# A change to a kernel

A Trainium2 kernel in Tile. Each change is traced through the code before it is run; then its result is given, and at the end why.

## The inputs

From the reference program:

~~~python
D_MODEL = 1024
BATCH = 1
SEQ = 512
DEPTH = 2
CTX_LEN = 256
GRID_W = 64
ROPE_THETA = 10000.0
NORM_EPS = 1e-6
QBLOCK = 128
HEAD_DIM = 64
GROUP_W = D_MODEL // 4
MIX_W = 4 * GROUP_W
A_HEADS = GROUP_W // HEAD_DIM
A_KV_HEADS = A_HEADS // 2
SSM_HEAD_DIM = 64
SSM_HEADS = GROUP_W // SSM_HEAD_DIM
SSM_STATE = 128
SSM_GROUPS = 2
SSM_CONV = 3
SSM_CHUNK = 64
SSM_CONV_CH = GROUP_W + 2 * SSM_GROUPS * SSM_STATE
C_HEADS = GROUP_W // HEAD_DIM
C_KV_HEADS = C_HEADS // 2
WINDOW = 128
MLA_HEADS = 4
MLA_V_DIM = GROUP_W // MLA_HEADS
MLA_NOPE = 64
MLA_ROPE = 32
MLA_Q_RANK = 192
MLA_KV_RANK = 128
D_FF = 2816
FFN_CONV = 3
A_COLS = (A_HEADS + 2 * A_KV_HEADS) * HEAD_DIM
B_COLS = GROUP_W + SSM_CONV_CH + 2 * SSM_HEADS
C_COLS = (C_HEADS + 2 * C_KV_HEADS) * HEAD_DIM
D_COLS = MLA_Q_RANK + MLA_KV_RANK + MLA_ROPE
IN_COLS = A_COLS + B_COLS + C_COLS + D_COLS
IN_SPLITS = [A_COLS, A_COLS + B_COLS, A_COLS + B_COLS + C_COLS]
~~~

The reference program's inputs, by name, type and shape:

~~~text
x: float32 [1, 512, 1024]
c: float32 [1, 1024]
ctx: float32 [1, 256, 1024]
c_ctx: float32 [1024]
norm1_w: float32 [2, 1024]
w_mod: float32 [2, 1024, 6144]
b_mod: float32 [2, 6144]
w_in: float32 [2, 1024, 2408]
attn_q_norm: float32 [2, 64]
attn_k_norm: float32 [2, 64]
ssm_conv_w: float32 [2, 768, 3]
ssm_conv_b: float32 [2, 768]
ssm_dt_bias: float32 [2, 2, 4]
ssm_a_log: float32 [2, 2, 4]
ssm_d: float32 [2, 4]
ssm_norm_w: float32 [2, 256]
win_sink: float32 [2, 4]
mla_q_norm: float32 [2, 192]
mla_w_uq: float32 [2, 192, 384]
mla_kv_norm: float32 [2, 128]
mla_w_ukv: float32 [2, 128, 512]
w_out: float32 [2, 1024, 1024]
norm2_w: float32 [2, 1024]
ffn_w_up: float32 [2, 1024, 5632]
ffn_conv_w: float32 [2, 2816, 3]
ffn_conv_b: float32 [2, 2816]
ffn_w_down: float32 [2, 2816, 1024]
final_norm_w: float32 [1024]
~~~

## The kernel

This version passes the check below. Parts that the changes do not touch are left out, as marked.

~~~python
from contextlib import ExitStack
import numpy as np
import concourse.bass as bass
import concourse.tile as tile
from concourse import mybir
from concourse._compat import with_exitstack
F32 = mybir.dt.float32
F32R = mybir.dt.float32r
BF16 = mybir.dt.bfloat16
I32 = mybir.dt.int32
AF = mybir.ActivationFunctionType
ALU = mybir.AluOpType
AX = mybir.AxisListType
D = 1024
SEQ = 512
CTX = 256
TOK = SEQ + CTX
DEPTH = 2
KD = D // 128
D_FF = 2816
NJ = D_FF // 128
HD = 64
GRID_W = 64
THETA = 10000.0
EPS = 1e-6
NEG = -1e30
QS = HD ** -0.5
DS = 96 ** -0.5
GRP = 2
LOOK = 2
N_S3 = 40
N_W8 = 6
N_RAW = 3
LAT = slice(0, SEQ)
CT = slice(SEQ, TOK)
SEG = [LAT, CT]
SEGW = [SEQ, CTX]
PARTS = [
    ("n1", 8), ("n2", 8), ("bmod", 48), ("qn", 1), ("kn", 1), ("scw", 18), ("scb", 6), ("snw", 2),
    ("sd", 2), ("mqn", 2), ("mkn", 1), ("fcw", 66), ("fcb", 22), ("sink", 4), ("dtb", 8), ("alog", 8),
]
POFF = {}
_o = 0
for _n, _w in PARTS:
    POFF[_n] = (_o, _w)
    _o += _w
NPAR = _o
CONSTS = [("cosA", 512), ("sinA", 512), ("cosM", 512), ("sinM", 512), ("ident", 128), ("uf", 128), ("ub", 128),
          ("negf", 128), ("negb", 128), ("ones", 128), ("bones", 128), ("sel", 2), ("fnw", 8)]
COFF = {}
_o = 0
for _n, _w in CONSTS:
    COFF[_n] = (_o, _w)
    _o += _w
NCON = _o
SWAP16 = [(i + 16) % 32 for i in range(32)]
SWAP8 = [(i // 16) * 16 + (i + 8) % 16 for i in range(32)]
T_AQ, T_AK, T_CQ, T_CK, T_Z, T_X, T_B, T_C, T_DQ, T_DX, T_DKV = 0, 2, 3, 5, 6, 8, 10, 12, 14, 15, 16
NT_IN = 17
@with_exitstack
def trunk(ctx: ExitStack, tc: tile.TileContext, a, out):
    nc = tc.nc
    pe, act, dve, pool = nc.tensor, nc.scalar, nc.vector, nc.gpsimd
    P1 = ctx.enter_context(tc.tile_pool(name="keep", bufs=1))
    PW = ctx.enter_context(tc.tile_pool(name="work", bufs=2))
    PX = ctx.enter_context(tc.tile_pool(name="spill", bufs=1, space=bass.MemoryType.DRAM))
    xd = PX.tile([128, KD, TOK], F32, name="xd")
    PS = ctx.enter_context(tc.tile_pool(name="ps", bufs=2, space=bass.MemoryType.PSUM))
    def b2(name):
        return PS.tile([128, 1024], F32, tag="b2", name=name, bufs=2)
    def b1(name):
        return PS.tile([128, 512], F32, tag="b1", name=name, bufs=4)
    def acc(name, segs):
        return [b1(name)[:, 0:SEGW[s]] for s in segs]
    def acc2(name, segs):
        t = b2(name)
        return [t[:, SEG[s]] for s in segs]
    def s3(name, dt=F32, shape=(TOK,)):
        n = int(np.prod(shape))
        t = PW.tile([128, TOK], dt, tag="s3", name=name, bufs=N_S3)[:, :n]
        if len(shape) == 2:
            t = t.rearrange("p (a b) -> p a b", b=shape[1])
        elif len(shape) == 3:
            t = t.rearrange("p (a b c) -> p a b c", b=shape[1], c=shape[2])
        return t
    def w8(name, shape=(2, 1024), dt=F32R):
        n = int(np.prod(shape))
        t = PW.tile([128, 2048], dt, tag="w8", name=name, bufs=N_W8)[:, :n]
        if len(shape) == 2:
            t = t.rearrange("p (a b) -> p a b", b=shape[1])
        elif len(shape) == 3:
            t = t.rearrange("p (a b c) -> p a b c", b=shape[1], c=shape[2])
        return t
    def raw_tile(shape=(1024,)):
        return PW.tile([128, *shape], F32, tag="raw", name="raw", bufs=N_RAW)
    def tiny(name, w=48):
        return PW.tile([128, 48], F32, tag="tiny", name=name, bufs=32)[:, :w]
    def mm(out, lhsT, rhs, start, stop, **kw):
        pe.matmul(out, lhsT, rhs, start=start, stop=stop, **kw)
    def split(hi, lo, src):
        act.copy(hi, src)
        dve.tensor_tensor(lo, src, hi.bitcast(F32), op=ALU.subtract)
    def psplit(hi, lo, src):
        act.copy(hi, src)
        pool.tensor_tensor(lo, src, hi.bitcast(F32), op=ALU.subtract)
    def run(*streams):
        live = [[g, w, 0.0] for g, w in streams]
        while live:
            s = min(live, key=lambda e: e[2])
            try:
                next(s[0])
                s[2] += 1.0 / s[1]
            except StopIteration:
                live.remove(s)
    def chain(*gens):
        for g in gens:
            yield from g
    x = []
    def get_x(src, sl=slice(0, TOK)):
        x.clear()
        for m in range(KD):
            x.append(s3(f"x{m}"))
            nc.scalar.dma_start(x[m][:, sl], src[:, m, sl])
    cT = P1.tile([128, KD, 2], F32, tag="cT", name="cT")
    nc.sync.dma_start(cT, a["cT"])
    con = P1.tile([128, NCON], F32, tag="con", name="con")
    par = [P1.tile([128, NPAR], F32, tag=f"par{l}", name=f"par{l}") for l in range(DEPTH)]
    nc.scalar.dma_start(par[0], a["par"][0])
    nc.scalar.dma_start(con, a["con"])
    get_x(a["xT"])
    nc.scalar.dma_start(par[1], a["par"][1])
    cb = P1.tile([128, 3, 128], BF16, tag="cb", name="cb")
    nc.scalar.dma_start(cb, a["cb"])
    def C(n):
        o, w = COFF[n]
        return con[:, o:o + w]
    def par_at(l, n, i=0, w=1):
        o, _ = POFF[n]
        return par[l][:, o + i:o + i + w]
    ident, ones, bones = C("ident"), C("ones"), C("bones")
    cact = P1.tile([128, KD, 32], F32, tag="cact", name="cact")
    dve.memset(cact, 0.0)
    act.activation(cact[:, :, 0:2], cT, AF.Silu)
    mod = [P1.tile([128, 2, 48], F32, tag=f"mod{l}", name=f"mod{l}") for l in range(DEPTH)]
    def mod_chunks(l, chs):
        for ch in chs:
            pb = b2("psm")
            ps, pt = pb[:, 0:512], pb[:, 512:520]
            for q in range(2):
                wm = w8("wm", (4, 512), F32)
                nc.sync.dma_start(wm, a["wmod"][l, ch, q])
                for g in range(4):
                    mm(ps[32 * g:32 * g + 32, :], cact[:, 4 * q + g, :], wm[:, g, :], q == 0, q == 1,
                       tile_position=(0, 32 * g))
                yield
            row = s3("mrow", F32, (512,))
            act.copy(row, ps)
            for i in range(4):
                mm(pt[:, 2 * i:2 * i + 2], row[:, 128 * i:128 * i + 128], C("sel"), True, True)
            dve.tensor_tensor(
                mod[l][:, :, 4 * ch:4 * ch + 4], pt[:, 0:8].rearrange("p (i t) -> p t i", t=2),
                par_at(l, "bmod", 4 * ch, 4).unsqueeze(1).to_broadcast([128, 2, 4]), op=ALU.add)
            yield
    def load_w(src, n=KD * 128):
        raw = raw_tile()[:, :n]
        nc.sync.dma_start(raw, src)
        hl = w8("hl")
        split(hl[:, 0, :n], hl[:, 1, :n], raw)
        return hl
    def rstd_cols(ps, n, w):
        v, y, t = tiny("nv", w), tiny("ny", w), tiny("nt", w)
        dve.tensor_scalar(v, ps[:, :w], 1.0 / n, EPS, op0=ALU.mult, op1=ALU.add)
        dve.tensor_scalar(t.bitcast(I32), v.bitcast(I32), 1, None, op0=ALU.logical_shift_right)
        dve.tensor_scalar(y.bitcast(I32), t.bitcast(I32), -1.0, float(0x5F3759DF), op0=ALU.mult, op1=ALU.add)
        for _ in range(3):
            dve.scalar_tensor_tensor(t, y, -0.5, v, op0=ALU.mult, op1=ALU.mult)
            dve.tensor_tensor(t, t, y, op=ALU.mult)
            dve.scalar_tensor_tensor(y, t, 1.5, y, op0=ALU.add, op1=ALU.mult)
        return y
    def bcast(cols, segs, tiles, heads=1):
        for s, ps in zip(segs, tiles):
            for i in range(SEGW[s] // 128):
                for e in range(heads):
                    j = (SEG[s].start // 128 + i) * heads + e
                    n = 128 // heads
                    src, dst = cols[:, j:j + 1].to_broadcast([128, n]), ps[n * e:n * e + n, 128 * i:128 * i + 128]
                    if heads == 1:
                        pe.transpose(dst, src, ident)
                    else:
                        mm(dst, src, ident, True, True, tile_position=(0, n * e))
        return tiles
    def tok_sums(ps, sqs, segs, rhs, w=1):
        for s in segs:
            for j in range(SEG[s].start // 128, SEG[s].stop // 128):
                for i, (sq, r) in enumerate(sqs):
                    mm(ps[:, w * j:w * j + w], sq[:r, 128 * j:128 * j + 128], rhs[:r, :], i == 0, i == len(sqs) - 1)
    def res_rstd(s):
        sl, w = SEG[s], SEGW[s]
        sq0 = s3("sqa")[:, :w]
        act.activation(sq0, x[0][:, sl], AF.Square)
        for t in x[1:]:
            sq = s3("sq")[:, :w]
            act.activation(sq, t[:, sl], AF.Square)
            dve.tensor_tensor(sq0, sq0, sq, op=ALU.add)
        ps = b1("psn")
        for j in range(w // 128):
            mm(ps[:, j:j + 1], sq0[:, 128 * j:128 * j + 128], ones[:, 0:1], True, True)
        y = rstd_cols(ps, D, w // 128)
        t = b1("psr")[:, :w]
        for j in range(w // 128):
            pe.transpose(t[:, 128 * j:128 * j + 128], y[:, j:j + 1].to_broadcast([128, 128]), ident)
        return t
    def modnorm(l, wname, isc, ish, segs):
        sc = tiny("msc", 16).rearrange("p (s k) -> p s k", k=8)
        dve.scalar_tensor_tensor(sc, mod[l][:, :, isc * 8:isc * 8 + 8], 1.0,
                                 par_at(l, wname, 0, 8).unsqueeze(1).to_broadcast([128, 2, 8]),
                                 op0=ALU.add, op1=ALU.mult)
        hi = [s3(f"hhi{k}", F32R) for k in range(KD)]
        lo = [s3(f"hlo{k}", F32R) for k in range(KD)]
        for s in segs:
            rs = res_rstd(s)
            sl = SEG[s]
            for k in range(KD):
                t = s3("ht")[:, :SEGW[s]]
                sh = mod[l][:, s, ish * 8 + k:ish * 8 + k + 1]
                dve.scalar_tensor_tensor(t, x[k][:, sl], sc[:, s, k:k + 1], rs, op0=ALU.mult, op1=ALU.mult)
                act.activation(hi[k][:, sl], t, AF.Identity, bias=sh)
                dve.scalar_tensor_tensor(lo[k][:, sl], t, sh, hi[k][:, sl].bitcast(F32), op0=ALU.add,
                                         op1=ALU.subtract)
        return hi, lo
    def gemm(items):
        posts = []
        def step():
            for g in list(posts):
                if next(g, posts) is posts:
                    posts.remove(g)
        w = items[0][0]()
        for i, (_, begin) in enumerate(items):
            quanta, post = begin(w)
            for q, _ in enumerate(quanta):
                if q == 0 and i + 1 < len(items):
                    w = items[i + 1][0]()
                step()
                yield
            if next(post, posts) is not posts:
                posts.append(post)
        while posts:
            step()
            yield
    def dense(ps, hl, h, segs, mw=128):
        hi, lo = h
        for s, p in zip(segs, ps):
            for k in range(KD):
                for j, (wi, hh) in enumerate(((0, hi), (0, lo), (1, hi))):
                    mm(p[:mw], hl[:, wi, k * 128:k * 128 + mw], hh[k][:, SEG[s]],
                       k == 0 and j == 0, k == KD - 1 and j == 2)
                if k % 4 == 3:
                    yield
    def mixers(l, h, fill_scan):
        wc = l < DEPTH - 1
        both = [0, 1]
        qsegs = both if wc else [0]
        QW = TOK if wc else SEQ
        def in_tile(t, segs, post, mw=128):
            def begin(hl):
                ps = acc("psi", segs)
                return dense(ps, hl, h, segs, mw), post(ps)
            return (lambda: load_w(a["win"][l, t]), begin)
        def rope(dst, src, cos, sin, mask, rows=slice(0, 128)):
            sh = s3("rsh")
            dve.stream_shuffle(sh[rows, LAT], src[rows, LAT], mask)
            dve.tensor_tensor(dst[rows, LAT], src[rows, LAT], cos[rows], op=ALU.mult)
            pool.tensor_tensor(sh[rows, LAT], sh[rows, LAT], sin[rows], op=ALU.mult)
            dve.tensor_tensor(dst[rows, LAT], dst[rows, LAT], sh[rows, LAT], op=ALU.add)
        class Half:
            def __init__(self, prep, score, todo, vhl, yf, hh, tok0, sink, ctxq):
                self.__dict__.update(locals())
        def scores(hf, qi):
            hf.prep()
            ps = b2("pss")
            if hf.ctxq:
                for i in range(2):
                    hf.score(ps[:, 512 * i:512 * i + 512], i)
                v = ps.rearrange("p (i w) -> p i w", w=512)[:, :, 0:CTX]
                nm, sm, p = tiny("nm", 2), tiny("sm", 2), s3("p", F32, (2, CTX))
                dve.tensor_reduce(nm, v, axis=AX.X, op=ALU.max, negate=True)
                n, t0 = 2, 0
# ... lines 288 to 326 left out
        def values(hf):
# ... lines 328 to 336 left out
            t = PW.tile([64, 256], F32, tag="yt", name="yt", bufs=2)
# ... lines 338 to 359 left out
        def once(f):
            box = []
            def g():
                if not box:
                    box.append(f())
                return box[0]
            return g
        def gqa(q, k, vt, sinkp, banded, ys):
# ... lines 368 to 390 left out
                    def get_q(kv=kv, rh=rh, rl=rl):
                        qh = s3("qh", F32R)
                        act.copy(qh[rh, :QW], q[kv][rh, :QW])
                        pool.tensor_tensor(qh[rl, :QW], q[kv][rh, :QW], qh[rh, :QW].bitcast(F32), op=ALU.subtract)
                        return qh
                    get_q = once(get_q)
                    def prep(get_kv=get_kv, get_q=get_q):
                        get_kv()
                        get_q()
                    def sink(hd=hd):
                        return None if sinkp is None else (sinkp[0][:, hd:hd + 1], sinkp[1][:, hd:hd + 1])
                    def sc_mm(ps, q0, c0, w, masks=(), get_kv=get_kv, get_q=get_q, rh=rh):
                        kh, kl = get_kv()[:2]
                        qh = get_q()
                        qs = slice(q0, q0 + 128)
                        for o in range(0, w, 512):
                            n = min(512, w - o)
                            mm(ps[:, o:o + n], qh[:, qs], kh[:, c0 + o:c0 + o + n], True, False)
                            ms = [m for m in masks if o <= m[1] < o + n]
                            mm(ps[:, o:o + n], qh[rh, qs], kl[rh, c0 + o:c0 + o + n], False, not ms)
                            for i, (mi, mo) in enumerate(ms):
                                mm(ps[:, mo:mo + 128], cb[:, 0, :], cb[:, mi, :], False, i == len(ms) - 1)
                    def vhl(get_kv=get_kv):
                        return get_kv()[2]
                    def yf(get_kv=get_kv):
                        return get_kv()[3]
# ... lines 417 to 441 left out
                        def score(ps, qi, sc_mm=sc_mm):
                            sc_mm(ps, 512 + 128 * qi, cpos, CTX)
                        halves.append(Half(prep, score, CTX2, vhl, yf, hh, SEQ, sink, True))
            return attention(halves)
        qn = tiny("qn", 1)
        dve.tensor_scalar(qn, par_at(l, "qn"), QS, None, op0=ALU.mult)
        def a_post(dst, w, segs):
            def post(ps):
                sq, qw = s3("sq"), s3("qw")
                for s, p in zip(segs, ps):
                    act.activation(sq[:, SEG[s]], p, AF.Square)
                    act.activation(qw[:, SEG[s]], p, AF.Copy, scale=w)
                yield
                pn = b1("psn")
                tok_sums(pn, [(sq, 128)], segs, bones[:, 0:128:64], 2)
                y = rstd_cols(pn, HD, 12 if len(segs) > 1 else 8)
                rope(dst, qw, C("cosA"), C("sinA"), SWAP16)
                yield
                yield
                rs = bcast(y, segs, acc2("psr", segs), 2)
                dve.tensor_tensor(dst[:, LAT], dst[:, LAT], rs[0], op=ALU.mult)
                if len(segs) > 1:
                    dve.tensor_tensor(dst[:, CT], qw[:, CT], rs[1], op=ALU.mult)
                yield
            return post
        aq, ak = [s3("aq0"), s3("aq1")], s3("ak")
        cq, ck = [], []
        vta, vtc = [], []
        dtr = tiny("dtr", 48).rearrange("p (c e) -> p c e", e=8)
        a_items = [in_tile(T_AQ + i, qsegs, a_post(aq[i], qn, qsegs)) for i in range(2)]
        a_items.append(in_tile(T_AK, both, a_post(ak, par_at(l, "kn"), both)))
        def v_item(j, box=[]):
            def load():
                if j == 0:
                    vta.append(s3("vta", F32, (6, 128)))
                    vtc.append(s3("vtc", F32, (6, 128)))
                    box[:] = [(k0, k1, load_w(a["wv"][l][:, 264 * k0:264 * k1], (k1 - k0) * 264))
                              for k0, k1 in ((0, 3), (3, 6), (6, 8))]
            def begin(_):
                pv = b1("psv")
                sl = slice(128 * j, 128 * j + 128)
                def quanta():
                    for k0, k1, hl in box:
                        for k in range(k0, k1):
                            wsl = slice((k - k0) * 264, (k - k0) * 264 + 264)
                            for jj, (hh, wi) in enumerate(((h[0], 0), (h[1], 0), (h[0], 1))):
                                mm(pv[:, 0:264], hh[k][:, sl], hl[:, wi, wsl], k == 0 and jj == 0,
                                   k == KD - 1 and jj == 2)
                    yield
                def post():
                    act.copy(vta[0][:, j, :], pv[:, 0:128])
                    act.copy(vtc[0][:, j, :], pv[:, 128:256])
                    dve.tensor_copy(dtr[:, j, :], pv[:, 256:264])
                    yield
                return quanta(), post()
            return load, begin
        v_items = [v_item(j) for j in range(6)]
        def c_post(sc, segs, box):
            def post(ps):
                dst = s3("cqk")
                box.append(dst)
                qw = s3("qw", F32, (SEQ,))
                act.activation(qw, ps[0], AF.Copy, scale=sc)
                if len(segs) > 1:
                    act.activation(dst[:, CT], ps[1], AF.Copy, scale=sc)
                yield
                rope(dst, qw, C("cosA"), C("sinA"), SWAP16)
                yield
            return post
        c_items = [in_tile(T_CQ + i, qsegs, c_post(QS, qsegs, cq)) for i in range(2)]
        c_items.append(in_tile(T_CK, both, c_post(1.0, both, ck)))
        dq, dkv, d_low = [], [], []
        def d_post(box, segs, r, then=None):
            def post(ps):
                box.append(s3("dlow"))
                t = box[-1]
                for s, p in zip(segs, ps):
                    act.copy(t[0:r, SEG[s]], p[0:r])
                yield
                if then:
                    yield from then()
            return post
        def norm_split(srcs, n, segs, res):
            W = TOK if len(segs) > 1 else SEQ
# ... lines 526 to 545 left out
        def q_then():
            mqn = tiny("mqn", 2)
            dve.tensor_scalar(mqn, par_at(l, "mqn", 0, 2), DS, None, op0=ALU.mult)
            kr.append(s3("kr"))
            rr = slice(64, 96)
            rope(kr[0], dq[1], C("cosM"), C("sinM"), SWAP8, rr)
            act.copy(kr[0][rr, CT], dq[1][rr, CT])
            yield from norm_split([(dq[0], 128, mqn[:, 0:1]), (dq[1], 64, mqn[0:64, 1:2])], 192, qsegs, d_low)
        ckv = []
        def kv_then():
            yield from norm_split([(dkv[0], 128, par_at(l, "mkn"))], 128, both, ckv)
# ... lines 557 to 561 left out
        def x_post(i, segs):
            W = TOK if len(segs) > 1 else SEQ
            def post(ps):
                c = s3("cv")
                for s, p in zip(segs, ps):
                    b, e, w = SEG[s].start, SEG[s].stop, SEGW[s]
                    act.activation(c[:, b:e], p, AF.Identity, bias=hw[:, 18 + i:19 + i], scale=hw[:, 3 * i + 1:3 * i + 2])
                    dve.scalar_tensor_tensor(c[:, b + 1:e], p[:, 0:w - 1], hw[:, 3 * i:3 * i + 1], c[:, b + 1:e],
                                             op0=ALU.mult, op1=ALU.add)
                    dve.scalar_tensor_tensor(c[:, b:e - 1], p[:, 1:w], hw[:, 3 * i + 2:3 * i + 3], c[:, b:e - 1],
                                             op0=ALU.mult, op1=ALU.add)
                yield
                dst, th = s3(f"xbc{i}"), s3("th")
                xbc.append(dst)
                act.activation(th[:, :W], c[:, :W], AF.Tanh)
                dve.scalar_tensor_tensor(dst[:, :W], th[:, :W], 1.0, c[:, :W], op0=ALU.add, op1=ALU.mult)
                yield
            return post
        def z_post(ps):
            zs.append(s3("zs"))
            zh, th = s3("zh"), s3("th")
            for s, p in zip(qsegs, ps):
                act.activation(th[:, SEG[s]], p, AF.Tanh, scale=0.5)
                act.activation(zh[:, SEG[s]], p, AF.Copy, scale=0.5)
            dve.scalar_tensor_tensor(zs[-1][:, :QW], th[:, :QW], 1.0, zh[:, :QW], op0=ALU.add, op1=ALU.mult)
            yield
# ... lines 588 to 593 left out
        def c8(t):
            return t.rearrange("p (c e) -> p c e", e=8)
        def dch(t):
            return t.rearrange("p (d c h) -> p d c h", d=2, c=6)
        def cdh(t):
            return t.rearrange("p (c d h) -> p d c h", c=6, d=2)
        def col(t, d, c):
            return t[:, 24 * d + 4 * c:24 * d + 4 * c + 4]
# ... lines 602 to 639 left out
            def xt(c):
                return xtk[c // 3][:, c % 3, :]
            def bt(c):
                return btk[c // 3][:, c % 3, :]
            def hs(c, d):
                return hin[2 * d + c // 3][:, c % 3, :]
# ... lines 646 to 754 left out
        def mla():
# ... lines 756 to 773 left out
            def up_q(t):
                ps = acc("psq", qsegs)
                for i, r in ((0, 128), (1, 64)):
                    for jj, (wi, lo) in enumerate(((0, 0), (0, 1), (1, 0))):
                        for s, p in zip(qsegs, ps):
                            mm(p, wq[:r, wi, i, 128 * t:128 * t + 128], cqs[i][lo][:r, SEG[s]], i == 0 and jj == 0,
                               i == 1 and jj == 2)
                return ps
# ... lines 782 to 789 left out
            for pr in range(2):
# ... lines 791 to 817 left out
                for hh in range(2):
                    hd = 2 * pr + hh
                    def sc_mm(ps, q0, segs, get_pair=get_pair, hh=hh):
                        qh_, ql_, kh_, kl_ = get_pair()[0][hh]
                        qs = slice(q0, q0 + 128)
                        for jj, (q_, k_) in enumerate(((qh_, kh_), (ql_, kh_), (qh_, kl_))):
                            for o, sl in segs:
                                mm(ps[:, o:o + sl.stop - sl.start], q_[0:96, qs], k_[0:96, sl], jj == 0, jj == 2)
                    def yf(get_pair=get_pair):
                        return get_pair()[1]
                    def vhl(hd=hd):
                        return vd[hd]
                    def no_sink():
                        return None
                    for hb in range(2):
                        def score(ps, qi, hb=hb, sc_mm=sc_mm):
                            sc_mm(ps, 256 * hb + 128 * qi, ((0, LAT), (512, CT)))
                            return TOK, 0
                        halves.append(Half(get_pair, score, ALL6, vhl, yf, hh, 256 * hb, no_sink, False))
                    if wc:
                        def score(ps, qi, sc_mm=sc_mm):
                            sc_mm(ps, 512 + 128 * qi, ((0, CT),))
                        halves.append(Half(get_pair, score, CTX2, vhl, yf, hh, SEQ, no_sink, True))
            yield from attention(halves)
        nsink = tiny("nsink", 4)
        dve.tensor_scalar(nsink, par_at(l, "sink", 0, 4), -1.0, None, op0=ALU.mult)
        y_a, y_c = [], []
        run((gemm(a_items + v_items), 1.0))
        run((gqa(aq, ak, vta[0], None, False, y_a), 1.0), (gemm(c_items), 0.4))
        run((gqa(cq, ck[0], vtc[0], (par_at(l, "sink", 0, 4), nsink), True, y_c), 1.0),
            (gemm(d_items + b_items), 1.2))
        run((scan(), 1.0), (fill_scan, 1.0))
        yhi, ylo = [], []
        def y_split(ys):
            for y in ys:
                yhi.append(s3("yhi", F32R))
                ylo.append(s3("ylo", F32R))
                psplit(yhi[-1][:, :QW], ylo[-1][:, :QW], y[:, :QW])
                yield
        run((mla(), 1.0), (y_split(y_a + y_b + y_c), 0.2))
        for y in y_d:
            yhi.append(s3("yhi", F32R))
            ylo.append(s3("ylo", F32R))
            split(yhi[-1][:, :QW], ylo[-1][:, :QW], y[:, :QW])
        get_x(a["xT"] if l == 0 else xd, slice(0, QW))
        for m0 in range(0, KD, 2):
            hls = [load_w(a["wout"][l, m]) for m in (m0, m0 + 1)]
            pss = [acc2("pso", qsegs) for _ in range(2)]
            for i, s in enumerate(qsegs):
                for m, hl, ps in zip((m0, m0 + 1), hls, pss):
                    run((dense([ps[i]], hl, (yhi, ylo), [s]), 1.0))
                    sl = SEG[s]
                    dve.scalar_tensor_tensor(x[m][:, sl], ps[i], mod[l][:, s, 16 + m:17 + m], x[m][:, sl], op0=ALU.mult,
                                             op1=ALU.add)
    def ffn(l):
        wc = l < DEPTH - 1
        segs = [0, 1] if wc else [0]
        W = TOK if wc else SEQ
        h = modnorm(l, "n2", 4, 3, segs)
        def down(us, hls, last):
            for ss in ([[s] for s in segs] if last else [segs]):
                for m in range(KD):
                    ps = acc2("psd", segs) if not last else [b2("psd")[:, 0:SEGW[ss[0]]]]
                    for i, u in enumerate(us):
                        for j, (wi, ui) in enumerate(((0, 0), (0, 1), (1, 0))):
                            for s, p in zip(ss, ps):
                                mm(p, hls[i][:, wi, 128 * m:128 * m + 128], u[ui][:, SEG[s]], i == 0 and j == 0,
                                   i == len(us) - 1 and j == 2)
                    for s, p in zip(ss, ps):
                        sl = SEG[s]
                        dve.scalar_tensor_tensor(x[m][:, sl], p, mod[l][:, s, 40 + m:41 + m], x[m][:, sl],
                                                 op0=ALU.mult, op1=ALU.add)
                    yield
        us, cs, hls = [], {}, {}
        def gate(j):
            def post(pg):
                c = s3("fc")
                cs[j] = c
                for s, p in zip(segs, pg):
                    b, e, w = SEG[s].start, SEG[s].stop, SEGW[s]
                    act.activation(c[:, b:e], p, AF.Identity, bias=par_at(l, "fcb", j),
                                   scale=par_at(l, "fcw", 3 * j + 1))
                    dve.scalar_tensor_tensor(c[:, b + 1:e], p[:, 0:w - 1], par_at(l, "fcw", 3 * j), c[:, b + 1:e],
                                             op0=ALU.mult, op1=ALU.add)
                    dve.scalar_tensor_tensor(c[:, b:e - 1], p[:, 1:w], par_at(l, "fcw", 3 * j + 2), c[:, b:e - 1],
                                             op0=ALU.mult, op1=ALU.add)
                act.activation(c[:, :W], c[:, :W], AF.Silu)
                yield
            return post
        def up(j):
            def post(pa):
                c = cs.pop(j)
                u = (s3("uhi", F32R), s3("ulo", F32R))
                for s, p in zip(segs, pa):
                    dve.tensor_tensor(c[:, SEG[s]], c[:, SEG[s]], p, op=ALU.mult)
                split(u[0][:, :W], u[1][:, :W], c[:, :W])
                us.append(u)
                yield
            return post
        def up_item(j, i, post):
            def begin(hl):
                ps = acc("psu", segs)
                return dense(ps, hl, h, segs), post(ps)
            return (lambda: load_w(a["wup"][l, j, i])), begin
        def down_item(j0):
            def load():
                return [load_w(a["wdn"][l, j]) for j in range(j0, j0 + GRP)]
            def begin(hls):
                return down(us[j0:j0 + GRP], hls, j0 + GRP == NJ), iter(())
            return load, begin
        items = []
        for j in range(NJ):
            items += [up_item(j, 1, gate(j)), up_item(j, 0, up(j))]
            if j % GRP == 0 and j:
                items.append(down_item(j - GRP))
        items.append(down_item(NJ - GRP))
        run((gemm(items), 1.0))
    run((mod_chunks(0, (2, 3, 0, 1)), 1.0))
    for l in range(DEPTH):
        h = modnorm(l, "n1", 1, 0, [0, 1])
        if l:
            for m in range(KD):
                nc.scalar.dma_start(xd[:, m, LAT], x[m][:, LAT])
        fill = [mod_chunks(l, range(4, 12))]
        if l + 1 < DEPTH:
            fill.append(mod_chunks(l + 1, (2, 3, 0, 1)))
        mixers(l, h, chain(*fill))
        ffn(l)
    rs = res_rstd(0)
    for m in range(KD):
        o = s3("o")[:, :SEQ]
        dve.scalar_tensor_tensor(o, x[m][:, LAT], C("fnw")[:, m:m + 1], rs, op0=ALU.mult, op1=ALU.mult)
        nc.sync.dma_start(out[m], o)
def _tables(n, rot_dim):
    rows = n // GRID_W
    row = np.repeat(np.arange(rows, dtype=np.float32), GRID_W)
    col = np.tile(np.arange(GRID_W, dtype=np.float32), rows)
    half = rot_dim // 2
    inv = np.power(np.float32(THETA), -np.arange(0, half, 2, dtype=np.float32) / np.float32(half)).astype(np.float32)
    ar, ac = row[:, None] * inv[None, :], col[:, None] * inv[None, :]
    ang = np.concatenate([ar, ar, ac, ac], axis=-1).astype(np.float32)
    q = rot_dim // 4
    sign = np.where((np.arange(rot_dim) // q) % 2 == 0, -1.0, 1.0).astype(np.float32)
    return np.cos(ang).T.astype(np.float32), (np.sin(ang) * sign).T.astype(np.float32)
def _layout(inp):
    g = {k: np.asarray(v) for k, v in inp.items()}
    f = np.float32
    o = {}
    L = DEPTH
    def kt(w):
        return w.reshape(L, w.shape[1] // 128, 128, w.shape[2])
    xx = np.concatenate([g["x"][0], g["ctx"][0]], axis=0)
    o["xT"] = xx.T.reshape(KD, 128, TOK).transpose(1, 0, 2)
    o["cT"] = np.stack([g["c"][0], g["c_ctx"]], axis=-1).reshape(KD, 128, 2).transpose(1, 0, 2)
    o["wmod"] = g["w_mod"].reshape(L, 2, 4, 128, 12, 512).transpose(0, 4, 1, 3, 2, 5)
    w = g["w_in"]
# ... lines 974 to 989 left out
    def put(n, arr):
        b, wd = POFF[n]
        p[:, :, b:b + wd] = arr
    def cols_(arr):
        return arr.reshape(L, -1, 128).transpose(0, 2, 1)
# ... lines 995 to 997 left out
    put("qn", np.tile(g["attn_q_norm"], (1, 2))[..., None])
    put("kn", np.tile(g["attn_k_norm"], (1, 2))[..., None])
# ... lines 1000 to 1014 left out
    def putc(n, arr):
        b, wd = COFF[n]
        c[:, b:b + wd] = arr
    ca, sa = _tables(SEQ, HD)
    cm, sm = _tables(SEQ, 32)
    putc("cosA", np.tile(ca, (2, 1)))
    putc("sinA", np.tile(sa, (2, 1)))
    putc("cosM", np.tile(cm, (4, 1)))
    putc("sinM", np.tile(sm, (4, 1)))
# ... lines 1024 to 1032 left out
    sel = np.zeros((128, 2), f)
# ... lines 1034 to 1045 left out
def kernel(**inputs):
# ... lines 1047 to 1051 left out
    for n, v in lay.items():
        arrays[f"in_{n}_dram"] = v
        a[n] = nc.dram_tensor(f"in_{n}_dram", v.shape, mybir.dt.from_np(v.dtype), kind="ExternalInput").ap()
    out = nc.dram_tensor("out_0_dram", (KD, 128, SEQ), F32, kind="ExternalOutput").ap()
# ... lines 1056 to 1061 left out
~~~

## The check

Each version is built for the chip and then run in the instruction-level simulator with its race detector on. The run must end, and the outputs must be finite and agree with the reference within bounds. A version can fail by a data race, a semaphore race, a deadlock, NaN or inf, wrong values, a read of memory that it has not written, or a refusal by the build. The simulator fills memory that was never written with NaN and refuses most reads of bytes that still belong to an earlier tile. Tile gives a tile its slot at its first write; tiles of one tag take their slots in the order in which the code first writes them, while other ready work may be reordered; a deadlock over slots is found when the kernel is built.

## Change 1, to the kernel above

~~~diff
--- before.py
+++ after.py
@@ -26,15 +26,20 @@
 NEG = -1e30
 QS = HD ** -0.5
 DS = 96 ** -0.5
-GRP = 2
+GROUPS = (2, 4, 6, 8, 10, 12, 14, 16, 19)
 LOOK = 2
 N_S3 = 40
 N_W8 = 6
 N_RAW = 3
+POOLK = (1, 3, 5, 7)
+UPS = [(j, i) for j in range(NJ) for i in (1, 0)]
+LASTM = 5
+H2 = [(slice(0, 256), 0), (slice(256, SEQ), 0)]
 LAT = slice(0, SEQ)
 CT = slice(SEQ, TOK)
 SEG = [LAT, CT]
 SEGW = [SEQ, CTX]
+LC = [(LAT, 0), (CT, 1)]
 PARTS = [
     ("n1", 8), ("n2", 8), ("bmod", 48), ("qn", 1), ("kn", 1), ("scw", 18), ("scb", 6), ("snw", 2),
     ("sd", 2), ("mqn", 2), ("mkn", 1), ("fcw", 66), ("fcb", 22), ("sink", 4), ("dtb", 8), ("alog", 8),
@@ -45,8 +50,9 @@
     POFF[_n] = (_o, _w)
     _o += _w
 NPAR = _o
-CONSTS = [("cosA", 512), ("sinA", 512), ("cosM", 512), ("sinM", 512), ("ident", 128), ("uf", 128), ("ub", 128),
-          ("negf", 128), ("negb", 128), ("ones", 128), ("bones", 128), ("sel", 2), ("fnw", 8)]
+CONSTS = [("ident", 128), ("ones", 128), ("sel", 2), ("fnw", 8), ("cosA", 512), ("sinA", 512), ("cosM", 512),
+          ("sinM", 512), ("uf", 128), ("ub", 128), ("negf", 128), ("negb", 128), ("bones", 128)]
+N_CON0 = 266
 COFF = {}
 _o = 0
 for _n, _w in CONSTS:
@@ -116,21 +122,18 @@
         for g in gens:
             yield from g
     x = []
-    def get_x(src, sl=slice(0, TOK)):
-        x.clear()
+    def get_x(src, sl=slice(0, TOK), new=True):
+        if new:
+            x[:] = [s3(f"x{m}") for m in range(KD)]
         for m in range(KD):
-            x.append(s3(f"x{m}"))
-            nc.scalar.dma_start(x[m][:, sl], src[:, m, sl])
+            nc.sync.dma_start(x[m][:, sl], src[:, m, sl])
     cT = P1.tile([128, KD, 2], F32, tag="cT", name="cT")
-    nc.sync.dma_start(cT, a["cT"])
     con = P1.tile([128, NCON], F32, tag="con", name="con")
     par = [P1.tile([128, NPAR], F32, tag=f"par{l}", name=f"par{l}") for l in range(DEPTH)]
-    nc.scalar.dma_start(par[0], a["par"][0])
-    nc.scalar.dma_start(con, a["con"])
-    get_x(a["xT"])
-    nc.scalar.dma_start(par[1], a["par"][1])
     cb = P1.tile([128, 3, 128], BF16, tag="cb", name="cb")
-    nc.scalar.dma_start(cb, a["cb"])
+    nc.sync.dma_start(cT, a["cT"])
+    nc.sync.dma_start(par[0], a["par"][0])
+    nc.sync.dma_start(con[:, :N_CON0], a["con"][:, :N_CON0])
     def C(n):
         o, w = COFF[n]
         return con[:, o:o + w]
@@ -167,15 +170,25 @@
         hl = w8("hl")
         split(hl[:, 0, :n], hl[:, 1, :n], raw)
         return hl
-    def rstd_cols(ps, n, w):
-        v, y, t = tiny("nv", w), tiny("ny", w), tiny("nt", w)
+    def rstd_steps(ps, n, w, y):
+        v, t = tiny("nv", w), tiny("nt", w)
         dve.tensor_scalar(v, ps[:, :w], 1.0 / n, EPS, op0=ALU.mult, op1=ALU.add)
+        yield
         dve.tensor_scalar(t.bitcast(I32), v.bitcast(I32), 1, None, op0=ALU.logical_shift_right)
+        yield
         dve.tensor_scalar(y.bitcast(I32), t.bitcast(I32), -1.0, float(0x5F3759DF), op0=ALU.mult, op1=ALU.add)
+        yield
         for _ in range(3):
             dve.scalar_tensor_tensor(t, y, -0.5, v, op0=ALU.mult, op1=ALU.mult)
+            yield
             dve.tensor_tensor(t, t, y, op=ALU.mult)
+            yield
             dve.scalar_tensor_tensor(y, t, 1.5, y, op0=ALU.add, op1=ALU.mult)
+            yield
+    def rstd_cols(ps, n, w):
+        y = tiny("ny", w)
+        for _ in rstd_steps(ps, n, w, y):
+            pass
         return y
     def bcast(cols, segs, tiles, heads=1):
         for s, ps in zip(segs, tiles):
@@ -194,40 +207,122 @@
             for j in range(SEG[s].start // 128, SEG[s].stop // 128):
                 for i, (sq, r) in enumerate(sqs):
                     mm(ps[:, w * j:w * j + w], sq[:r, 128 * j:128 * j + 128], rhs[:r, :], i == 0, i == len(sqs) - 1)
-    def res_rstd(s):
-        sl, w = SEG[s], SEGW[s]
-        sq0 = s3("sqa")[:, :w]
-        act.activation(sq0, x[0][:, sl], AF.Square)
-        for t in x[1:]:
-            sq = s3("sq")[:, :w]
-            act.activation(sq, t[:, sl], AF.Square)
-            dve.tensor_tensor(sq0, sq0, sq, op=ALU.add)
-        ps = b1("psn")
-        for j in range(w // 128):
-            mm(ps[:, j:j + 1], sq0[:, 128 * j:128 * j + 128], ones[:, 0:1], True, True)
-        y = rstd_cols(ps, D, w // 128)
-        t = b1("psr")[:, :w]
-        for j in range(w // 128):
-            pe.transpose(t[:, 128 * j:128 * j + 128], y[:, j:j + 1].to_broadcast([128, 128]), ident)
-        return t
-    def modnorm(l, wname, isc, ish, segs):
-        sc = tiny("msc", 16).rearrange("p (s k) -> p s k", k=8)
-        dve.scalar_tensor_tensor(sc, mod[l][:, :, isc * 8:isc * 8 + 8], 1.0,
-                                 par_at(l, wname, 0, 8).unsqueeze(1).to_broadcast([128, 2, 8]),
-                                 op0=ALU.add, op1=ALU.mult)
-        hi = [s3(f"hhi{k}", F32R) for k in range(KD)]
-        lo = [s3(f"hlo{k}", F32R) for k in range(KD)]
-        for s in segs:
-            rs = res_rstd(s)
-            sl = SEG[s]
-            for k in range(KD):
-                t = s3("ht")[:, :SEGW[s]]
-                sh = mod[l][:, s, ish * 8 + k:ish * 8 + k + 1]
-                dve.scalar_tensor_tensor(t, x[k][:, sl], sc[:, s, k:k + 1], rs, op0=ALU.mult, op1=ALU.mult)
-                act.activation(hi[k][:, sl], t, AF.Identity, bias=sh)
-                dve.scalar_tensor_tensor(lo[k][:, sl], t, sh, hi[k][:, sl].bitcast(F32), op0=ALU.add,
-                                         op1=ALU.subtract)
-        return hi, lo
+    class Norm:
+        def __init__(self, parts, mods=None, srcs=()):
+            self.parts, self.mods, self.srcs, self.ps, self.hls = parts, mods, srcs, None, None
+            self.sq, self.hi, self.lo, self.t, self.gens = {}, [], [], {}, []
+        def prefetch(self):
+            self.hls = [load_w(src) for src in self.srcs]
+        def start(self, i, wait=0):
+            self.gens.append(self.stats(i, wait))
+        def tick(self, n=1):
+            for _ in range(n):
+                if self.gens and next(self.gens[0], self) is self:
+                    self.gens.pop(0)
+        def drain(self):
+            while self.gens:
+                self.tick()
+        def square(self, m, sl, eng):
+            n = m if m in (0, 7) else 9
+            if n == 9:
+                sq = s3("sq")
+            else:
+                if n not in self.sq:
+                    self.sq[n] = s3(f"sq{n}")
+                sq = self.sq[n]
+            act.activation(sq[:, sl], x[m][:, sl], AF.Square)
+            if n == 9:
+                eng.tensor_tensor(self.sq[0][:, sl], self.sq[0][:, sl], sq[:, sl], op=ALU.add)
+        def stats(self, i, wait):
+            for _ in range(wait):
+                yield
+            if self.ps is None:
+                self.ps = b2("psnr")
+            sl = self.parts[i][0]
+            j0, j1 = sl.start // 128, sl.stop // 128
+            ps = self.ps[:, 768 + 8 * i:768 + 8 * i + j1 - j0]
+            for j in range(j0, j1):
+                for n, m in enumerate((0, 7)):
+                    mm(ps[:, j - j0:j - j0 + 1], self.sq[m][:, 128 * j:128 * j + 128], ones[:, 0:1], n == 0, n == 1)
+            yield
+            y = tiny("ny", j1 - j0)
+            yield from rstd_steps(ps, D, j1 - j0, y)
+            for j in range(j0, j1):
+                pe.transpose(self.ps[:, 128 * j:128 * j + 128], y[:, j - j0:j - j0 + 1].to_broadcast([128, 128]), ident)
+            yield
+        def scales(self, half):
+            l, wname, isc, _ = self.mods
+            if half == 0:
+                self.sct = tiny("msc", 16).rearrange("p (s k) -> p s k", k=8)
+            b = 4 * half
+            dve.scalar_tensor_tensor(self.sct[:, :, b:b + 4], mod[l][:, :, isc * 8 + b:isc * 8 + b + 4], 1.0,
+                                     par_at(l, wname, b, 4).unsqueeze(1).to_broadcast([128, 2, 4]),
+                                     op0=ALU.add, op1=ALU.mult)
+        def first(self, i, k):
+            sl, s = self.parts[i]
+            if i == 0 and k % 4 == 0:
+                self.scales(k // 4)
+            t = s3("ht")[:, :sl.stop - sl.start]
+            dve.scalar_tensor_tensor(t, x[k][:, sl], self.sct[:, s, k:k + 1], self.ps[:, sl], op0=ALU.mult, op1=ALU.mult)
+            self.t[i, k] = t
+        def step(self, i, k, stop=False):
+            l, _, _, ish = self.mods
+            sl, s = self.parts[i]
+            if not self.hi:
+                self.hi[:] = [s3(f"hhi{k}", F32R) for k in range(KD)]
+                self.lo[:] = [s3(f"hlo{k}", F32R) for k in range(KD)]
+            if (i, k) not in self.t:
+                self.first(i, k)
+            if k < KD - 1 and (k, stop) != (3, True):
+                self.first(i, k + 1)
+            t = self.t.pop((i, k))
+            sh = mod[l][:, s, ish * 8 + k:ish * 8 + k + 1]
+            hi, lo = self.hi[k][:, sl], self.lo[k][:, sl]
+            if k in POOLK:
+                act.activation(t, t, AF.Identity, bias=sh)
+                act.copy(hi, t)
+                pool.tensor_tensor(lo, t, hi.bitcast(F32), op=ALU.subtract)
+            else:
+                act.activation(hi, t, AF.Identity, bias=sh)
+                dve.scalar_tensor_tensor(lo, t, sh, hi.bitcast(F32), op0=ALU.add, op1=ALU.subtract)
+    def first_item(norm, tiles, halfway=None):
+        def load():
+            if norm.hls is None:
+                norm.prefetch()
+            return norm.hls
+        def begin(hls):
+            lat = [b1("psf") for _ in tiles]
+            ctx = []
+            if any(1 in segs for segs, _ in tiles):
+                t = b2("psf")
+                ctx = [t[:, 0:CTX], t[:, 512:512 + CTX], b1("psf")[:, 0:CTX]]
+            def quanta():
+                for i, (sl, s) in enumerate(norm.parts):
+                    norm.drain()
+                    if i == 0 and not halfway:
+                        norm.start(1)
+                    for k in range(KD):
+                        norm.step(i, k, i == 0 and halfway is not None)
+                        for hl, (segs, _), pl, pc in zip(hls, tiles, lat, ctx or lat):
+                            if s in segs:
+                                p = pc if s else pl[:, sl]
+                                for j, (wi, hh) in enumerate(((0, norm.hi), (0, norm.lo), (1, norm.hi))):
+                                    mm(p, hl[:, wi, k * 128:k * 128 + 128], hh[k][:, sl], k == 0 and j == 0,
+                                       k == KD - 1 and j == 2)
+                        if k == 3 and i == 0 and halfway:
+                            halfway()
+                        norm.tick(3)
+                        yield
+            def post():
+                gens = [po([pl, pc] if 1 in segs else [pl]) for (segs, po), pl, pc in zip(tiles, lat, ctx or lat)]
+                while gens:
+                    for g in list(gens):
+                        if next(g, gens) is gens:
+                            gens.remove(g)
+                        else:
+                            yield
+            return quanta(), post()
+        return load, begin, 4
     def gemm(items):
         posts = []
         def step():
@@ -235,10 +330,11 @@
                 if next(g, posts) is posts:
                     posts.remove(g)
         w = items[0][0]()
-        for i, (_, begin) in enumerate(items):
+        for i, (_, begin, *late) in enumerate(items):
+            late = late[0] if late else 0
             quanta, post = begin(w)
             for q, _ in enumerate(quanta):
-                if q == 0 and i + 1 < len(items):
+                if q == late and i + 1 < len(items):
                     w = items[i + 1][0]()
                 step()
                 yield
@@ -256,7 +352,8 @@
                        k == 0 and j == 0, k == KD - 1 and j == 2)
                 if k % 4 == 3:
                     yield
-    def mixers(l, h, fill_scan):
+    def mixers(l, norm, halfway, fill_scan):
+        h = (norm.hi, norm.lo)
         wc = l < DEPTH - 1
         both = [0, 1]
         qsegs = both if wc else [0]
@@ -468,8 +565,9 @@
         cq, ck = [], []
         vta, vtc = [], []
         dtr = tiny("dtr", 48).rearrange("p (c e) -> p c e", e=8)
-        a_items = [in_tile(T_AQ + i, qsegs, a_post(aq[i], qn, qsegs)) for i in range(2)]
-        a_items.append(in_tile(T_AK, both, a_post(ak, par_at(l, "kn"), both)))
+        a_tiles = [(qsegs, a_post(aq[i], qn, qsegs)) for i in range(2)]
+        a_tiles.append((both, a_post(ak, par_at(l, "kn"), both)))
+        a_items = [first_item(norm, a_tiles, halfway)]
         def v_item(j, box=[]):
             def load():
                 if j == 0:
@@ -860,34 +958,64 @@
             ylo.append(s3("ylo", F32R))
             split(yhi[-1][:, :QW], ylo[-1][:, :QW], y[:, :QW])
         get_x(a["xT"] if l == 0 else xd, slice(0, QW))
-        for m0 in range(0, KD, 2):
-            hls = [load_w(a["wout"][l, m]) for m in (m0, m0 + 1)]
-            pss = [acc2("pso", qsegs) for _ in range(2)]
-            for i, s in enumerate(qsegs):
-                for m, hl, ps in zip((m0, m0 + 1), hls, pss):
-                    run((dense([ps[i]], hl, (yhi, ylo), [s]), 1.0))
-                    sl = SEG[s]
-                    dve.scalar_tensor_tensor(x[m][:, sl], ps[i], mod[l][:, s, 16 + m:17 + m], x[m][:, sl], op0=ALU.mult,
-                                             op1=ALU.add)
-    def ffn(l):
+        norm2 = Norm(LC if wc else H2, (l, "n2", 4, 3), [a["wup"][l, j, i] for j, i in UPS[:3]])
+        def out_tile(m, hl, sl, s, tick=False):
+            ps = b1("pso")[:, :sl.stop - sl.start]
+            for k in range(KD):
+                if tick:
+                    norm2.tick()
+                for j, (wi, hh) in enumerate(((0, yhi), (0, ylo), (1, yhi))):
+                    mm(ps, hl[:, wi, k * 128:k * 128 + 128], hh[k][:, sl], k == 0 and j == 0, k == KD - 1 and j == 2)
+            dve.scalar_tensor_tensor(x[m][:, sl], ps, mod[l][:, s, 16 + m:17 + m], x[m][:, sl], op0=ALU.mult, op1=ALU.add)
+            norm2.square(m, sl, pool)
+        hls = {}
+        def get_hl(m):
+            if m < KD and m not in hls:
+                hls[m] = load_w(a["wout"][l, m])
+        for m in range(LASTM):
+            get_hl(m)
+            get_hl(m + 1)
+            for sl, s in (LC if wc else LC[:1]):
+                out_tile(m, hls[m], sl, s)
+        for m in range(LASTM, KD):
+            get_hl(m)
+        for i, (sl, s) in enumerate(norm2.parts):
+            for m in range(LASTM, KD):
+                out_tile(m, hls[m], sl, s, i > 0)
+                if m == LASTM and i == 0:
+                    norm2.prefetch()
+            if i == 0:
+                norm2.start(0, 4)
+        return norm2
+    def ffn(l, norm, nxt):
         wc = l < DEPTH - 1
         segs = [0, 1] if wc else [0]
         W = TOK if wc else SEQ
-        h = modnorm(l, "n2", 4, 3, segs)
+        h = (norm.hi, norm.lo)
         def down(us, hls, last):
-            for ss in ([[s] for s in segs] if last else [segs]):
+            for ss in ([[p] for p in nxt.parts] if last else [LC[:len(segs)]]):
                 for m in range(KD):
-                    ps = acc2("psd", segs) if not last else [b2("psd")[:, 0:SEGW[ss[0]]]]
+                    if last:
+                        ps = [b1("psd")[:, :ss[0][0].stop - ss[0][0].start]]
+                    else:
+                        ps = acc2("psd", segs)
+                    if last:
+                        nxt.tick(2)
                     for i, u in enumerate(us):
                         for j, (wi, ui) in enumerate(((0, 0), (0, 1), (1, 0))):
-                            for s, p in zip(ss, ps):
-                                mm(p, hls[i][:, wi, 128 * m:128 * m + 128], u[ui][:, SEG[s]], i == 0 and j == 0,
+                            for (sl, _), p in zip(ss, ps):
+                                mm(p, hls[i][:, wi, 128 * m:128 * m + 128], u[ui][:, sl], i == 0 and j == 0,
                                    i == len(us) - 1 and j == 2)
-                    for s, p in zip(ss, ps):
-                        sl = SEG[s]
+                    for (sl, s), p in zip(ss, ps):
                         dve.scalar_tensor_tensor(x[m][:, sl], p, mod[l][:, s, 40 + m:41 + m], x[m][:, sl],
                                                  op0=ALU.mult, op1=ALU.add)
+                        if last:
+                            nxt.square(m, sl, pool)
+                    if last and m == 0 and sl.start == 0:
+                        nxt.prefetch()
                     yield
+                if last and ss[0][0].start == 0:
+                    nxt.start(0, 2)
         us, cs, hls = [], {}, {}
         def gate(j):
             def post(pg):
@@ -919,35 +1047,63 @@
                 ps = acc("psu", segs)
                 return dense(ps, hl, h, segs), post(ps)
             return (lambda: load_w(a["wup"][l, j, i])), begin
-        def down_item(j0):
+        def down_item(j0, j1):
             def load():
-                return [load_w(a["wdn"][l, j]) for j in range(j0, j0 + GRP)]
+                return [load_w(a["wdn"][l, j]) for j in range(j0, j1)]
             def begin(hls):
-                return down(us[j0:j0 + GRP], hls, j0 + GRP == NJ), iter(())
+                return down(us[j0:j1], hls, j1 == NJ), iter(())
             return load, begin
-        items = []
-        for j in range(NJ):
-            items += [up_item(j, 1, gate(j)), up_item(j, 0, up(j))]
-            if j % GRP == 0 and j:
-                items.append(down_item(j - GRP))
-        items.append(down_item(NJ - GRP))
+        def post_of(j, i):
+            return gate(j) if i else up(j)
+        items = [first_item(norm, [(segs, post_of(j, i)) for j, i in UPS[:3]])]
+        start = 0
+        for j, i in UPS[3:]:
+            items.append(up_item(j, i, post_of(j, i)))
+            if i == 0 and j in GROUPS:
+                items.append(down_item(start, j))
+                start = j
+        items.append(down_item(start, NJ))
         run((gemm(items), 1.0))
-    run((mod_chunks(0, (2, 3, 0, 1)), 1.0))
+    def first_srcs(l):
+        return [a["win"][l, t] for t in (T_AQ, T_AQ + 1, T_AK)]
+    norm = Norm(LC, (0, "n1", 1, 0), first_srcs(0))
+    chunks = mod_chunks(0, (2, 0, 3, 1))
+    for _ in range(3):
+        next(chunks)
+    get_x(a["xT"])
+    for sl, _ in LC:
+        for m in range(KD):
+            norm.square(m, sl, dve)
+    for i in range(2):
+        norm.start(i)
+    norm.drain()
+    for _ in range(3):
+        next(chunks)
+    norm.prefetch()
+    def halfway():
+        for _ in chunks:
+            pass
+        nc.sync.dma_start(con[:, N_CON0:], a["con"][:, N_CON0:])
+        nc.sync.dma_start(cb, a["cb"])
+        nc.sync.dma_start(par[1], a["par"][1])
     for l in range(DEPTH):
-        h = modnorm(l, "n1", 1, 0, [0, 1])
         if l:
             for m in range(KD):
-                nc.scalar.dma_start(xd[:, m, LAT], x[m][:, LAT])
+                nc.sync.dma_start(xd[:, m, LAT], x[m][:, LAT])
         fill = [mod_chunks(l, range(4, 12))]
         if l + 1 < DEPTH:
             fill.append(mod_chunks(l + 1, (2, 3, 0, 1)))
-        mixers(l, h, chain(*fill))
-        ffn(l)
-    rs = res_rstd(0)
-    for m in range(KD):
-        o = s3("o")[:, :SEQ]
-        dve.scalar_tensor_tensor(o, x[m][:, LAT], C("fnw")[:, m:m + 1], rs, op0=ALU.mult, op1=ALU.mult)
-        nc.sync.dma_start(out[m], o)
+        norm = mixers(l, norm, None if l else halfway, chain(*fill))
+        nxt = Norm(LC, (l + 1, "n1", 1, 0), first_srcs(l + 1)) if l + 1 < DEPTH else Norm(H2)
+        ffn(l, norm, nxt)
+        norm = nxt
+    norm.start(1)
+    for i, (sl, _) in enumerate(norm.parts):
+        norm.drain()
+        for m in range(KD):
+            o = s3("o")[:, :CTX]
+            dve.scalar_tensor_tensor(o, x[m][:, sl], C("fnw")[:, m:m + 1], norm.ps[:, sl], op0=ALU.mult, op1=ALU.mult)
+            nc.sync.dma_start(out[m][:, sl], o)
 def _tables(n, rot_dim):
     rows = n // GRID_W
     row = np.repeat(np.arange(rows, dtype=np.float32), GRID_W)
~~~

### Trace

1. The diff, in order.
- Constants: `GROUPS`, `POOLK`, `UPS`, `LASTM`, `H2`, `LC`; `CONSTS` reordered, with `N_CON0 = 266`.
- Loads: all on `nc.sync`; `con` in two parts; `cb` and `par[1]` later; `get_x` makes its eight tiles first.
- `rstd_cols` becomes the generator `rstd_steps`.
- `res_rstd` and `modnorm` become `Norm` (tags s3, tiny, and one b2 tile `psnr`) and `first_item` (b1, b2 `psf`, w8).
- `gemm` takes a `late` index.
- The output projection uses b1 `pso`, squares x as it goes, and prefetches.
- `ffn`: groups from `GROUPS`; the last down runs by part with ticks.
- The driver: mod chunks in order 2, 0, 3, 1; `halfway`; the final norm in halves.

2. Are constants read before their DMA? The first four widths are 128+128+2+8 = 266, which equals `N_CON0`. Code before `halfway` uses only `ident`, `ones` and `sel`, all in the first part. `cosA`, `sinA` and `bones` are first read in `a_post`, written after the quanta that call `halfway`. `putc` places by `COFF`, so host and kernel agree. `cb` and `par[1]` serve gqa and layer 1, both later. No early read.

3. Does layer 0 read `mod` before its chunk? `mod_chunks` yields three times per chunk. The first three `next` calls finish chunk 2 (columns 8..11), and the next three finish chunk 0 (columns 0..3). `step(0,0)` calls `scales(0)`, which reads 8..11; shifts for k = 0..3 read columns 0..3. At k=3, `(k, stop) != (3, True)` is false, so `first(0,4)` is not called. `halfway` then writes chunks 3 and 1. `step(0,4)` calls `first(0,4)` and so `scales(1)`, which reads 12..15, now written. Part 1 reuses `sct`. Every column has its writer first.

4. Is the sum of squares right? m=0 writes `sq[0]`, m=7 writes `sq[7]`, and m=1..6 are added into `sq[0]`. The two matmuls (`n == 0` starts, `n == 1` adds) cover eight tiles. In layer 1's projection, m=0..4 square 0:512 whole and m=5..7 square the halves in `H2`; `norm2.start(0, 4)` follows m=7 of part 0. Every column read is written.

5. Can a start flag in `psnr` spoil an open sum? The tile has two banks; sums sit at columns 768 and 776, in bank 1, as do the CT transposes at 512..767. The PSUM page of the Trainium skill says a starting matmul clears the written-bits of the whole bank but not its data, and that matmuls complete in program order. For each j the start and the add are adjacent in the code, and nothing else writes that tile between them. A finished sum keeps its data, so no partial is lost.

In `first_item` with `H2`, `pl[:, 0:256]` is complete over all k before part 1 starts at 256:512 of the same bank. The three tiles have separate banks, and the two ctx views in `t` start at 0 and 512, again separate banks.

6. Do b2's two slots suffice? In layer 0 `psnr` holds one through part 1, and `halfway` runs two `psm` tiles in turn. `psf` is created in `begin`, before `halfway`, so are three live? A slot is given at first write, and `psf` is first written in part 1, after both `psm` tiles have been read. Peak is two. In layer 1's mixers the `psf` b2 tile is never written, since q tiles have `segs` [0] and the k tile uses the b1 view; it takes no slot by the rule stated for Tile.

7. Do b1's four slots suffice? `lat` takes three and the b1 ctx view the fourth. The composite post yields after each inner step, so the first `next` runs only tile 0's reads, freeing `lat[0]`. The next item's psum takes that slot: `lat[1]`, `lat[2]`, ctx, psv, four live. The following `step()` reads tile 1, the next tile 2 and its ctx. In layer 0's ffn, `psu[1]` is written in quanta 2 and 3, after `up(0)` and `gate(1)` have run. No wait needs a later release.

8. Does `up(1)` pop `cs[1]` too soon? Layer 1 is tightest: `dense` has two quanta. The post's first `next` runs `gate(0)`; q0's step runs `up(0)`, which pops `cs[0]`; q1's step runs `gate(1)`. Only then does `next(post)` run `up(1)`. The key exists, and `us` grows in order j. Down groups are (0,2)…(14,16), (16,19), (19,22), covering 22; `up(21)` appends on its first `next`, before the last slice is taken.

9. Do the six w8 slots hold?
- Last down: three weights plus three from `nxt.prefetch()`, six.
- Projection: 5, 6, 7 plus three prefetched, six.
- Mixers first item: three, and at q==4 the v weights add three, six. In layer 0 the `wm` tiles come at k=3, before q==4, and cycle through the three free slots.
- Entering (16,19) and (19,22): three plus the running item's one, four.

All earlier users are written before these points. Six is reached and not exceeded.

10. Do the s3 slots hold? First item: x 8, hi/lo 16, sq 2 plus temporaries, two `ht`: about 30. Before down(16,19): 24 + u16..u18 6 + c and u19 3 = 33. Projection: y 16 + x 8 + sq 3. All are below 40. The left-out mixer parts are unchanged in the diff.

11. Stats timing: a stats generator has 14 yields plus its wait. Projection gives 24 ticks for 18; the last down gives 16 for 16. `norm.drain()` completes any rest before `first` reads `ps`. Then `start(1)` with 24 ticks, and a drain at part 1. In the driver's tail, `start(1)` and `drain` precede the output reads. Closed by `drain`.

12. Operand legality: `pool.tensor_tensor` in `square` and `step` uses SBUF tiles only; the Trainium skill's GPSIMD page forbids PSUM there, and none appears. Odd k biases `t` in place, copies to hi, and subtracts; the result is the same split as before. `self.hi[:] =` fills the lists that `h` already holds. `Norm(H2)` has empty `srcs` and never calls `step`. Outputs go to `out[m][:, sl]`, two halves covering 512.

13. x lifetime: layer 1 stores LAT to `xd` before `mixers`, and `get_x` reads it back after; layer 0 rereads `xT`. CT of x in layer 1 is only read by the norm, before the reload. DRAM tile order is tracked by Tile.

14. Weighing: no step left a fault. The riskiest new access is layer 0's b2 use, with `psnr`, `psm` and `psf`; it closes because `psf` is first written in part 1, after `halfway()` at `k == 3 and i == 0`. The exact fit of six w8 slots comes next. Remaining doubt lies in left-out lines and the unwritten `psf` tile. The forecast is a pass.

Verdict before the run: it passes the check (chance of passing: 85 in 100).

### Result

The version passed the check.

## Why change 1 passed

A near version deadlocked:

~~~text
DeadlockException: Deadlock detected!
Tile wm_332 (needed by I-333, InstDMACopy from kernel.py::153) is waiting for a slot of tag 'w8' of pool 'work' (bufs=6); all of that tag's slots are held by hl_169, hl_174, hl_179, hl_256, hl_261, hl_266.
Tile raw_1787 (needed by I-1788, InstDMACopy from kernel.py::168) is waiting for a slot of tag 'raw' (without tag= or offset=, a tile's tag is its name) of pool 'work' (bufs=3); all of that tag's slots are held by raw_1287, raw_900, raw_919.
If the tiles on a line above must be live at the same time, raise bufs= for their tag or give some of them another tag.
  line 1166, in kernel: with tile.TileContext(nc) as tc:
~~~

From that version to this one (the hunks that bear on the fault; 16 others are left out):

~~~diff
--- before.py
+++ after.py
@@ -284,7 +312,8 @@
                         if k == 3 and i == 0 and halfway:
                             halfway()
+                        norm.tick(3)
                         yield
             def post():
-                gens = [po([pl, pc] if 1 in segs else [pl]) for (_, segs, po), pl, pc in zip(tiles, lat, ctx or lat)]
+                gens = [po([pl, pc] if 1 in segs else [pl]) for (segs, po), pl, pc in zip(tiles, lat, ctx or lat)]
                 while gens:
                     for g in list(gens):
@@ -294,5 +323,5 @@
                             yield
             return quanta(), post()
-        return load, begin
+        return load, begin, 4
     def gemm(items):
         posts = []
@@ -302,8 +331,9 @@
                     posts.remove(g)
         w = items[0][0]()
-        for i, (_, begin) in enumerate(items):
+        for i, (_, begin, *late) in enumerate(items):
+            late = late[0] if late else 0
             quanta, post = begin(w)
             for q, _ in enumerate(quanta):
-                if q == 0 and i + 1 < len(items):
+                if q == late and i + 1 < len(items):
                     w = items[i + 1][0]()
                 step()
~~~

The tightest place is tag `w8`, with `N_W8 = 6`, inside the first item of layer 0. That item holds three `hl` tiles through k = 7. `halfway()` runs at `k == 3` and writes `wm` tiles of the same tag. Those feed chunks 3 and 1, and `scales(1)` for k = 4 reads what chunk 3 writes.

`return load, begin, 4` with `if q == late` starts the v weights' three `hl` tiles only after k = 4. The `wm` tiles come first, in code order, and have three slots.

The near version ended with `return load, begin` and tested `q == 0`. Three `hl` tiles of the next item were written after k = 0, before `wm`. Its message matches: `wm_332` waits, and six `hl` tiles hold the tag, `hl_169`, `hl_174`, `hl_179` likely the first item's and `hl_256`, `hl_261`, `hl_266` likely the v item's. The first three cannot free until k = 7, which needs `mod` from `wm`; the others wait for normalised tiles of all k. The `raw_1787` line is likely a consequence.

The deciding rule, slots given in code order of first write, comes from the stated rules of Tile; the message shows its effect.

On a chip. No chip run of this version is shown, and a pass in the simulator leaves that open.

The trace in hindsight. Step 9 decided it: three plus three is six, and "the `wm` tiles come at k=3, before `q==4`" is the very order that the near version lacked. Step 14 ranked the b2 fit above it, though the demonstrated deadlock lay in `w8`; step 14 put `w8` next.

Recounted: 266 constant columns; 14 yields, so 18 against 24 ticks and 16 against 16; 33 s3 tiles before the group (16, 19); down groups covering 22.

The pass settles the doubt over the unwritten `psf` tile of layer 1 and the left-out mixer lines behind step 10, as far as the build and simulator go.

To carry over. When weights for a next item are loaded early in a tag that a mid-item callback also writes, list that tag's first writes in code order at the callback. Check that its tiles get slots before tiles whose release depends on the callback's result fill the tag.
